# A change to a kernel

A Trainium2 kernel in Tile. Each change is traced through the code before it is run; then its result is given, and at the end why.

## The inputs

From the reference program:

~~~python
D_MODEL = 1024
BATCH = 1
SEQ = 128
DEPTH = 2
DEC_BATCH = 1
DEC_SEQ = 1024
PAST_LEN = 256
F32 = jnp.float32
GRID_W = 64
N_HEADS = 8
N_KV = 2
HEAD_DIM = 64
Q_GROUP = N_HEADS // N_KV
ATT_WIDTH = N_HEADS * HEAD_DIM
KV_WIDTH = N_KV * HEAD_DIM
ROPE_AXIS_DIM = HEAD_DIM // 2
ROPE_THETA = 10000.0
Q_BLOCK = 128
SC_WIDTH = D_MODEL - ATT_WIDTH
CONV_WIDTH = 3
C_HEADS = 8
C_DK = D_MODEL // C_HEADS
C_DV = D_MODEL // C_HEADS
C_WIDTH = C_HEADS * C_DK
CHUNK = 32
D_FF = 2816
N_ATTN_LAYERS = (DEPTH + 1) // 2
N_REC_LAYERS = DEPTH // 2
EVEN_IN_WIDTH = ATT_WIDTH + 2 * KV_WIDTH + 3 * SC_WIDTH
EVEN_SPLITS = (ATT_WIDTH, ATT_WIDTH + KV_WIDTH, ATT_WIDTH + 2 * KV_WIDTH,
               ATT_WIDTH + 2 * KV_WIDTH + SC_WIDTH, ATT_WIDTH + 2 * KV_WIDTH + 2 * SC_WIDTH)
ALPHA = (2 * DEPTH) ** 0.25
BETA = (8 * DEPTH) ** -0.25
EPS = 1e-6
kernel_name = 'hybrid_diffusion_prefix_trunk_step'
_drawn_inputs = setup_inputs
def setup_inputs(seed: int = 0) -> dict:
    key = jax.random.key(seed)
    ks = jax.random.split(key, 25)
    def nrm(idx, shape, scale):
        return jax.random.normal(ks[idx], shape, F32) * scale
    d_in = D_MODEL ** -0.5
    return {
        'x_prompt': nrm(0, (BATCH, SEQ, D_MODEL), 1.0),
        'x_sample': nrm(1, (DEC_BATCH, DEC_SEQ, D_MODEL), 1.0),
        'cache_k': nrm(2, (DEC_BATCH, N_ATTN_LAYERS, PAST_LEN, N_KV, HEAD_DIM), 1.0),
        'cache_v': nrm(3, (DEC_BATCH, N_ATTN_LAYERS, PAST_LEN, N_KV, HEAD_DIM), 1.0),
        'state_hgrn': nrm(4, (DEC_BATCH, N_REC_LAYERS, 2, C_HEADS, C_DK, C_DV), 0.5),
        'c': nrm(5, (DEC_BATCH, D_MODEL), 1.0),
        'c_ctx': nrm(6, (D_MODEL,), 1.0),
        'w_mod': nrm(7, (DEPTH, D_MODEL, 6 * D_MODEL), 0.5 * d_in),
        'b_mod': nrm(8, (DEPTH, 6 * D_MODEL), 0.02),
        'ln1_g': 1.0 + nrm(9, (DEPTH, D_MODEL), 0.02),
        'ln1_b': nrm(10, (DEPTH, D_MODEL), 0.02),
        'ln2_g': 1.0 + nrm(11, (DEPTH, D_MODEL), 0.02),
        'ln2_b': nrm(12, (DEPTH, D_MODEL), 0.02),
        'attn_w_in': nrm(13, (N_ATTN_LAYERS, D_MODEL, EVEN_IN_WIDTH), d_in),
        'attn_q_gain': 1.0 + nrm(14, (N_ATTN_LAYERS, HEAD_DIM), 0.02),
        'attn_k_gain': 1.0 + nrm(15, (N_ATTN_LAYERS, HEAD_DIM), 0.02),
        'sconv_w': nrm(16, (N_ATTN_LAYERS, CONV_WIDTH, SC_WIDTH), CONV_WIDTH ** -0.5),
        'attn_w_out': nrm(17, (N_ATTN_LAYERS, ATT_WIDTH + SC_WIDTH, D_MODEL), (ATT_WIDTH + SC_WIDTH) ** -0.5 * BETA),
        'hgrn_w_in': nrm(18, (N_REC_LAYERS, D_MODEL, 5 * C_WIDTH), d_in),
        'hgrn_lb_logits': nrm(19, (DEPTH, 2, C_WIDTH), 0.5),
        'hgrn_norm_g': 1.0 + nrm(20, (N_REC_LAYERS, C_DV), 0.02),
        'hgrn_w_out': nrm(21, (N_REC_LAYERS, C_WIDTH, D_MODEL), C_WIDTH ** -0.5 * BETA),
        'ffn_w_up': nrm(22, (DEPTH, D_MODEL, 2 * D_FF), d_in),
        'ffn_conv_w': nrm(23, (DEPTH, CONV_WIDTH, 2 * D_FF), CONV_WIDTH ** -0.5),
        'ffn_w_down': nrm(24, (DEPTH, D_FF, D_MODEL), D_FF ** -0.5 * BETA),
    }
def setup_inputs(seed=0):
    import zlib
    import numpy as np
    out = dict(_drawn_inputs(seed))
    spreads = {}
    factors = {'cache_k': 8.0,
     'cache_v': 8.0,
     'state_hgrn': 8.0,
     'attn_q_gain': 8.0,
     'attn_k_gain': 9.023,
     'hgrn_norm_g': 48.764}
    for name, (base, spread) in spreads.items():
        noise = np.random.default_rng([zlib.crc32(name.encode()), seed]).standard_normal(out[name].shape)
        drawn = base * np.exp(spread * noise) if base else spread * noise
        out[name] = jnp.asarray(drawn.astype(out[name].dtype))
    for name, factor in factors.items():
        out[name] = (out[name] * factor).astype(out[name].dtype)
    return out
~~~

## The kernel

This version passes the check below. Parts that the changes do not touch are left out, as marked.

~~~python
from contextlib import ExitStack
import numpy as np
import concourse.bass as bass
import concourse.tile as tile
from concourse import mybir
from concourse.masks import make_identity
F32 = mybir.dt.float32
F32R = mybir.dt.float32r
U8 = mybir.dt.uint8
I32 = mybir.dt.int32
AF = mybir.ActivationFunctionType
ALU = mybir.AluOpType
# ... lines 13 to 17 left out
D = 1024
KT = 8
NT = 9
NTOK = 1152
FF = 2816
NF = 22
# ... lines 24 to 28 left out
PW = 1160
# ... lines 30 to 39 left out
FGROUPS = [[0, 1], [2, 3, 4, 5], [6, 7, 8, 9], [10, 11, 12, 13], [14, 15, 16, 17], [18, 19, 20, 21]]
# ... lines 41 to 46 left out
FILL = {"arrays": 2, "level": 4, "state": 2, "out": 4}
# ... lines 48 to 55 left out
def build(tc, ins, outs, consts):
# ... lines 57 to 61 left out
    hp = ctx.enter_context(tc.tile_pool(name="hp", reuse_waits="tile", bufs=1))
    dp = ctx.enter_context(tc.tile_pool(name="dp", bufs=1, space=bass.MemoryType.DRAM))
# ... lines 64 to 195 left out
    def ln_stats(z, small, two=False):
        st = small.tile([P, 2, 6], F32, tag="bst", bufs=3, name="bst")
        mv = small.tile([P, 4], F32, tag="bmv", bufs=3, name="bmv")
        for hf in range(2):
            nc.vector.bn_stats(st[:, hf, :], z[:, hf * 512:(hf + 1) * 512])
# ... lines 201 to 381 left out
    mod_todo = [(0, f0) for f0 in range(2048, 6144, 512)] + [(1, 0)]
# ... lines 383 to 502 left out
    with ExitStack() as st:
# ... lines 504 to 507 left out
        for j in range(4):
# ... lines 509 to 513 left out
            mod_chunk(*mod_todo.pop(0), pd, "d")
# ... lines 515 to 522 left out
            if j < 3:
                mod_chunk(*mod_todo.pop(0), pd, "d")
# ... lines 525 to 531 left out
    with ExitStack() as st:
# ... lines 533 to 543 left out
        steps = pieces
# ... lines 545 to 627 left out
        def flip(i):
            g, kt = steps[i]
# ... lines 630 to 649 left out
        def values(i, now):
            g, kt = steps[i]
# ... lines 652 to 693 left out
        with tc.manual_schedule(engines={ET.PE, ET.Activation}):
            after = None
            PVL = 4
            total = len(steps)
# ... lines 698 to 729 left out
    xd = [dp.tile([NTOK, D], F32, name=f"xd{n}") for n in range(2)]
# ... lines 731 to 743 left out
    def out_projection():
# ... lines 745 to 750 left out
        def w_unit(n):
            hf, kk = n // 4, n % 4
            return wload(w_out[2 * kk * P:2 * (kk + 1) * P, hf * 512:(hf + 1) * 512]
# ... lines 754 to 772 left out
        def products(t, hf):
            o = oidx(t)
            if hf == 0:
                pss[t] = pd.tile([P, 2, 512], F32, tag="d", name="psd")
            for k in range(KT):
                w = units[4 * hf + k // 2]
                mm3(pss[t][:, hf, :], (rhsA[0].k(k, o, P), rhsA[1].k(k, o, P)),
# ... lines 780 to 782 left out
        for t in range(NT - 1, -1, -1):
# ... lines 784 to 788 left out
            for hf in range(t > 5, 2):
                products(t, hf)
# ... lines 791 to 813 left out
    def down_unit(l, u):
        w_dn = ins["ffn_w_down"][l].rearrange("(f p) d -> p f d", p=P)
        f0, hf = (0, u) if u < 2 else (2 + 4 * ((u - 2) // 4) + 2 * (u % 2), (u - 2) // 2 % 2)
        return w_dn[:, f0:f0 + 2, hf * 512:(hf + 1) * 512], 2, 512
    sraws = []
    def ffn_up(l, hT, mod_list, steps, y):
# ... lines 820 to 880 left out
        P0, NP = N0 // 2, NF
        NO = 7 * (NP - P0)
        wts, S, pr = {}, {}, {}
        def pair_raws(p):
            if p < NP:
# ... lines 886 to 939 left out
        for n in range(N0):
            if n == 0:
                for c in (2, 1, 0):
                    todo = steps.get(c - 1, [])
# ... lines 944 to 957 left out
            if n:
                conv(n - 1)
            if n + 3 < N0 + 2:
                raws[n + 3] = wraw(*up_cols(l, n + 3))
            if n + 2 < N0:
                ws[n + 2] = wsplit(*raws.pop(n + 2))
            if n == 0:
                for t in range(NT - 1, -1, -1):
                    nc.sync.dma_start(rows_of(xd[l], t), y[t])
                ypool["st"].close()
            if n == 1:
                fgs.close()
                tps = ExitStack()
                tp = tps.enter_context(tc.tile_pool(name=f"tp{l}", reuse_waits="tile", bufs=1, side="right"))
                for m in (1, 2, 4):
                    ts[m] = [tp.tile([P, 4, HW], F32R, tag=f"T{m}{q}", name=f"T{m}{q}") for q in range(2)]
                ts[3] = [hT[q].halves[0][:, :, HW:2 * HW] for q in range(2)]
                held = tp.tile([P, 4, HW], F32, tag="u", bufs=2, name="held")
            if 1 <= n <= 4:
                sums(n - 1)
        conv_sums(N0 - 1)
        for j in range(4):
            put(3, j, held[:, j, :], nc.gpsimd if j == 1 else nc.vector)
        conv_end(N0 - 1)
        first.close()
        pq = fs.enter_context(tc.tile_pool(name=f"pq{l}", reuse_waits="tile", bufs=4, space=PSUM))
        nc.sync.dma_start(sd[l][P0 - 1], cvs.pop(N0 - 1))
        old = None
        mod = mod_steps(mod_list, fp, lambda: pq.tile([P, 2, 512], F32, tag="q", name="psq")[:, 0, :])
        for p in range(P0, NP):
            last = p == NP - 1
            u = tp.tile([P, 4, HW], F32, tag="u", bufs=2, name="u")
            us = [u[:, 2 * x:2 * x + 2, :] for x in range(2)]
            e1 = fp.tile([P, HW], F32, tag="e1", name="e1")
            for q in range(7):
                o = 7 * (p - P0) + q
                operand(o + 4)
                if last and q == 2:
                    for x in range(2):
                        raws[x] = wraw(*down_unit(l, x))
                if last and q == 2:
                    for f in range(2):
                        raw = tp.tile([P, 4, HW], F32, tag=f"T2{f}", name="sraw").rearrange(
                            "p a b -> p (a b)")[:, :2 * HO]
                        nc.sync.dma_start(raw, sd[l][f][:, :2 * HO])
                        sraws.append(raw)
                if last and q == 4:
                    dws[0] = wsplit(*raws.pop(0))
                if last and q > 4:
                    split_s(l, q - 5, None)
                ps = pq.tile([P, 2, 512], F32, tag="q", name="psq")
                if old and q == 0:
                    old["t2"] = conv_first(p - 1, 1, old["us"][1])
                    conv_rest(p - 1, 1, old["us"][1], old["t2"])
                    old["t1"] = conv_first(p - 1, 0, old["us"][0])
                if old and q == 1:
                    nc.scalar.activation(old["t2"], old["t2"], AF.Silu)
                    conv_rest(p - 1, 0, old["us"][0], old["t1"])
                if old and q == 2:
                    nc.vector.tensor_tensor(old["t1"], old["t1"], old["t2"], op=ALU.mult)
                if old and q == 3:
                    keep(p - 1, old["t1"])
                    if p == P0 + 12:
                        gate_store(l, 5)
                product(o, ps)
                add = nc.vector.tensor_tensor
                b, e = ps[:, :, :HW // 2], two(e1)
                c11, c12, c21, c22 = (two(u[:, x, :]) for x in range(4))
                if q == 0:
                    nc.scalar.activation(e, b, AF.Copy)
                elif q == 1:
                    add(c12, e, b, op=ALU.add)
                elif q == 2:
                    add(c21, c12, b, op=ALU.add)
                elif q == 3:
                    add(c22, c21, b, op=ALU.add)
                    add(c12, c12, b, op=ALU.add)
                elif q == 4:
                    add(c11, e, b, op=ALU.add)
                elif q == 5:
# ... lines 1038 to 1044 stand in the diff
        t2 = conv_first(NP - 1, 1, us[1])
        conv_rest(NP - 1, 1, us[1], t2)
        t1 = conv_first(NP - 1, 0, us[0])
        nc.scalar.activation(t2, t2, AF.Silu)
        conv_rest(NP - 1, 0, us[0], t1)
        dws[1] = wsplit(*raws.pop(1))
        nc.vector.tensor_tensor(t1, t1, t2, op=ALU.mult)
        keep(NP - 1, t1)
        tps.close()
        fs.close()
        open_y(2 + l)
    def sraw(l, f, pool):
        raw = pool.tile([P, 2 * HO], F32, tag="sraw", bufs=2, name="sraw")
        nc.sync.dma_start(raw, sd[l][f][:, :2 * HO])
        return raw
    dws, parts = {}, {}
    def split_s(l, f, dw):
        gi = next(i for i, grp in enumerate(FGROUPS) if f in grp)
        n, a = f - FGROUPS[gi][0], gi % 2
        if n == 0:
            parts[gi] = [Halves([hp.tile([P, 4, PW], F32R, tag=f"h{q}{a}", name=f"s{q}{a}")]) for q in range(2)]
        raw = sraws.pop(0)
        hi, lo = (p.k(n, 0, 2 * HO) for p in parts[gi])
        nc.scalar.activation(hi, raw, AF.Copy)
        nc.vector.tensor_tensor(lo, raw, r32(hi), op=ALU.subtract)
        if dw and f + 2 < NF:
            sraws.append(sraw(l, f + 2, dw))
    def ffn_down(l, xsrc, mod_list, dw, tail, pre):
        with ExitStack() as st:
            lp = st.enter_context(tc.tile_pool(name=f"lp{l}", reuse_waits="tile", bufs=1))
            pl = st.enter_context(tc.tile_pool(name=f"plF{l}", reuse_waits="tile", bufs=2, space=PSUM))
            su = st.enter_context(ExitStack())
            pd = su.enter_context(tc.tile_pool(name=f"pdD{l}", reuse_waits="tile", bufs=6, space=PSUM))
            y = new_y()
            NU = NF
            us, raws = dws, {}
            def split_unit(u):
                us[u] = wsplit(*raws.pop(u), (lp, 3) if u in (5, 6, 7, 8, 12, 13, 14, 18, 19, 20) else None)
            def raw_unit(u):
                if u < NU:
                    raws[u] = wraw(*down_unit(l, u))
            def lbank():
                return pl.tile([P, 512], F32, tag="l", name="psl")
            def x1_tile():
                return lp.tile([P, D], F32, tag="xx", bufs=2, name="x1")
            rows = lp.tile([P, 2, D], F32, name="rows")
            def products(ps, gi, t, units):
                o = oidx(t)
                s, m = parts[gi], len(FGROUPS[gi])
                for n in range(m):
                    w = us[units[n // 2]]
                    mm3(ps, (s[0].k(n, o, P), s[1].k(n, o, P)), (w[0][:, n % 2, :], w[1][:, n % 2, :]),
                        n == 0, n == m - 1)
            later, xxs, gb = [], {}, None
            def x1_pair(n):
                if n < 18:
                    xx = x1_tile()
                    for a in range(2):
                        hf, t = (n + a) // 9, NT - 1 - (n + a) % 9
                        xxs[n + a] = xx[:, a * 512:(a + 1) * 512]
                        nc.sync.dma_start(xxs[n + a], rows_of(xsum, t)[:, hf * 512:(hf + 1) * 512])
            nf = 2
            raw_unit(2)
            raw_unit(3)
            while len(sraws) < 2:
                sraws.append(sraw(l, 2 + len(sraws), dw))
            gb = affine_rows(lp, l, 0)
            nc.scalar.activation(gb, gb, AF.Copy, scale=ALPHA)
            xsum = xh[1]
            def residual_of(t, gb):
                x = x1_tile()
                nc.sync.dma_start(x, rows_of(xsrc, t))
                yield
                yield
                for a, op in enumerate((ALU.mult, ALU.add)):
                    nc.gpsimd.tensor_tensor(x, x, gb[:, a, :], op=op)
                    yield
                yield
                nc.sync.dma_start(rows_of(xsum, t), x)
                yield
            stream = [s for t in range(NT - 1, -1, -1) for s in (residual_of(t, gb),) * 6]
            mod = mod_steps(mod_list, lp, lbank)
            for gi, grp in enumerate(FGROUPS[:-1]):
                for hf in range(2):
                    cols = slice(hf * 512, (hf + 1) * 512)
                    units = [hf] if gi == 0 else [4 * gi - 2 + 2 * hf, 4 * gi - 1 + 2 * hf]
                    nxt = [2, 3] if units == [1] else [] if gi == 0 else [units[0] + 2, units[0] + 3]
                    last = gi == len(FGROUPS) - 2
                    if last and hf:
                        nxt += [units[0] + 4]
                    for t in range(NT - 1, -1, -1):
                        ps = pd.tile([P, 512], F32, tag="d", name="psd")
                        products(ps, gi, t, units)
                        if gi == 0:
                            nc.scalar.activation(y[t][:, cols], ps, AF.Copy)
                        else:
                            nc.vector.tensor_tensor(y[t][:, cols], y[t][:, cols], ps, op=ALU.add)
                        if t in (8, 6, 3) and nxt:
                            u = nxt.pop(0)
                            split_unit(u)
                            raw_unit(u + 2)
                        if t in (7, 5, 4, 2) and nf < FGROUPS[gi + 1][-1] + 1 and (t > 3 or gi == 0):
                            if gi == 0 or nf < FGROUPS[gi + 1][0] + 2 * (hf + 1):
                                split_s(l, nf, dw)
                                nf += 1
                        if gi == 1 and t == 1 and hf == 0:
                            gate_load(l, 5, rows)
                        if gi == len(FGROUPS) - 3 and t == 1 and hf:
# ... lines 1153 to 1159 stand in the diff
                        if last:
                            yy = y[t][:, cols]
                            n = 9 * hf + NT - 1 - t
                            if n % 2 == 0:
                                x1_pair(n + 2)
                            nc.gpsimd.tensor_tensor(yy, yy, rows[:, cond_of(t), cols], op=ALU.mult)
                            later.append((yy, xxs.pop(n)))
                            if len(later) > 2:
                                a, b = later.pop(0)
                                nc.vector.tensor_tensor(a, a, b, op=ALU.add)
            for a, b in later:
                nc.vector.tensor_tensor(a, a, b, op=ALU.add)
            assert next(mod, None) is None
            su.close()
            pw = st.enter_context(tc.tile_pool(name=f"pwF{l}", reuse_waits="tile", bufs=3, space=PSUM))
            gi = len(FGROUPS) - 1
            todo, behind, end = [], [], None
            def settle(t):
                nonlocal behind
                if end:
                    end()
                for f in behind:
                    f()
                behind = tail(t, y, gb, x1_tile, lbank, lp, todo)
            for t in range(NT - 1, -1, -1):
                ps = pw.tile([P, 2, 512], F32, tag="w", name="psw")
                products(ps[:, 0, :], gi, t, [NU - 4, NU - 3])
                if t == NT - 1:
                    split_unit(NU - 1)
                else:
                    settle(t + 1)
                if todo:
                    todo.pop(0)()
                products(ps[:, 1, :], gi, t, [NU - 2, NU - 1])
                if todo:
                    todo.pop(0)()
                p2 = ps.rearrange("p a b -> p (a b)")
                nc.vector.tensor_tensor(p2, p2, rows[:, cond_of(t), :], op=ALU.mult)
                end = ln_sums(y[t], p2, lp)
                if t in pre:
                    pre[t]()
            settle(0)
            for f in behind:
                f()
            return y
    w0, later0 = [], []
    def tail0(t, y, gb, x1_tile, bank, lp, todo):
        if t == NT - 1:
            ln_scales(0, 1)
            state["h"] = tuple(Halves([hp.tile([P, 4, PW], F32R, tag=f"h{q}0", name=f"h{q}0"),
                                       parts[len(FGROUPS) - 1][q].halves[0]]) for q in range(2))
        if t % 3 == 0:
            c = t // 3
            fs = [lambda bank, tmp, k0=k0: ln_out(c, y[3 * c:3 * c + 3], 0, 1, bank, tmp, state["h"], hsegs(c, False),
                                                  (k0,)) for k0 in range(0, KT, 2)]
            if c == 2:
                state["tmp"] = lp.tile([P, 2, D], F32, tag="gb", name="hts"), 0
            def tmp():
                ts, n = state["tmp"]
                state["tmp"] = ts, 1 - n
                return ts[:, n, :768]
            n = (0, 3, 4)[c]
            later0.extend(fs[n:])
            now = [lambda f=f: f(bank, tmp) for f in fs[:n]]
            if c:
                todo.append(lambda: None)
            now[2:2] = [lambda: None] * (c == 2)
            todo += now
        return []
    state = {}
    region = ExitStack()
    region.enter_context(tc.manual_schedule(engines=ALL))
    open_y(0)
    y = new_y()
    prj = ExitStack()
# ... lines 1235 to 1241 stand in the diff
    def first_raw(n):
        w0.append(wraw(wcols(w_in, (0, 1024, 3072)[n]), KT, P))
    def first_split(n):
        w0[n] = wsplit(*w0[n], eng=nc.vector)
        if n == 0:
            first_raw(2)
    y = ffn_down(0, xd[0], mod_todo[4:7], dw, tail0, {7: lambda: (first_raw(0), first_raw(1)), 4: lambda: first_split(0),
                                       2: lambda: first_split(1), 0: lambda: first_split(2)})
    dwx.close()
    hT = state["h"]
    gpx, gsx, psx = ExitStack(), ExitStack(), ExitStack()
    gp = gpx.enter_context(tc.tile_pool(name="gp", reuse_waits="tile", bufs=1))
    gs = gsx.enter_context(tc.tile_pool(name="gs", reuse_waits="tile", bufs=1))
    pm = psx.enter_context(tc.tile_pool(name="pmG", reuse_waits="tile", bufs=2, space=PSUM))
    pp = psx.enter_context(tc.tile_pool(name="ppG", reuse_waits="tile", bufs=2, space=PSUM))
    psc = psx.enter_context(tc.tile_pool(name="pscG", reuse_waits="tile", bufs=4, space=PSUM))
    masks = gs.tile([P, 7, P], U8, name="masks")
    m32 = gp.tile([P, 4, NTOK], I32, tag="X", name="m32").rearrange("p a b -> p (a b)")[:, :7 * P].rearrange(
        "p (a b) -> p a b", b=P)
    nc.sync.dma_start(m32, consts["masks"])
    ng = colB[:, 108:109]
    w_out = ins["hgrn_w_out"][0]
    shared = {}
    def persistent(name, shape):
        if name not in shared:
            shared[name] = gp.tile(shape, F32, tag=name, name=name)
        return shared[name]
    def chunk_steps(w, evac, c):
        ps = pp.tile([P, 512], F32, tag="p", name="psp")
        a = c * 384
        for k in range(KT):
            mm3(ps[:, :384], (w[0][:, k, :], w[1][:, k, :]),
                (hT[0].k(k, a, 384), hT[1].k(k, a, 384)), k == 0, k == KT - 1)
            if k == KT - 1:
                evac(c, ps[:, :384])
            yield True
    def pmt():
        return pm.tile([P, 512], F32, tag="m", name="psm")
    def pst():
        return psc.tile([P, 512], F32, tag="s", name="pss")
    def wtile(name):
        return gp.tile([P, 384], F32, tag="w", bufs=8, name=name)
    KBF, QAB, QAF, KBB = range(4)
    def scan_ap(X, a0, a1, c0, n, h):
        base = X[:, a0, c0:c0 + n]
        return bass.AP(base.tensor, base.offset,
                       [list(base.ap[0]), [2 * h, n // (2 * h)], [(a1 - a0) * NTOK + h, 2], [1, h]])
    def colsof(c):
        return slice(c * 384, (c + 1) * 384)
    def t3(ap):
        return ap.rearrange("p (a b) -> p a b", b=P)
    class Head:
        def __init__(self, h):
            self.h = h
            self.q = {}
            self.kk = {}
            self.km = {}
            self.done = set()
        def ev_f(self, dr):
            def ev(c, ps):
                if not hasattr(self, "fb"):
                    self.fb = gs.tile([P, 2, NTOK], F32, tag="fb", name="fb")
                col = dr * KT + self.h
                f = self.fb[:, dr, colsof(c)]
                nc.scalar.activation(f, ps, AF.Sigmoid)
                nc.scalar.activation(f, f, AF.Identity, bias=lbc[:, 0, col:col + 1], scale=lbc[:, 1, col:col + 1])
            return ev
        def ev_q(self, c, ps):
            self.q[c] = gp.tile([P, 384], F32, tag="q", bufs=3, name="q")
            nc.scalar.activation(self.q[c], ps, AF.Copy)
        def ev_i(self, c, ps):
            V = persistent("V", [P, NT, P])
            iT = wtile("iT")
            nc.scalar.activation(iT, ps, AF.Copy)
            def later():
                assert self.h == 0 or c in heads[self.h - 1].done
                pt = pmt()
                for q3 in range(3):
                    nc.tensor.transpose(pt[:, q3 * P:(q3 + 1) * P], iT[:, q3 * P:(q3 + 1) * P], ident)
                nc.scalar.activation(V[:, 3 * c:3 * c + 3, :].rearrange("p a b -> p (a b)"), pt[:, :384], AF.Copy)
            soon.append(later)
        def ev_g(self, c, ps):
            sg = persistent("sg", [P, NTOK])
            nc.scalar.activation(sg[:, colsof(c)], ps, AF.Silu)
            if self.h == 7:
                og_load(c)
        def begin(self):
            self.X = persistent("X", [P, 4, NTOK])
            self.sT = persistent("sT", [P, NT, P])
            self.T128 = gp.tile([P, 2, NT], F32, tag="T128", bufs=2, name="T128")
# ... lines 1332 to 1448 left out
    def og_load(c, a=0, n=EARLY):
        nc.sync.dma_start(r32(hT[1].ks(a, n, c * 384, 384)), ogd[a:a + n, :, colsof(c)].rearrange("h p n -> p h n"))
        if a == 0:
            late.append((at["steps"] + 8, lambda: og_split(c, a, n, nc.vector)))
# ... lines 1453 to 1481 left out
    at = {"steps": 0}
# ... lines 1483 to 1487 left out
    def projections():
# ... lines 1489 to 1503 left out
        late.append((at["steps"] + 2, rest))
        yield from early()
    def early():
        for t in range(NT - 1, -1, -1):
            pss = [pp.tile([P, 512], F32, tag="p", name="pse") for _ in range(2)]
            for h in range(EARLY):
                w = flat(wts[NS + h])
                for hf, ps in enumerate(pss):
                    cols = slice(hf * 512, (hf + 1) * 512)
# ... lines 1513 to 1520 left out
    def fill(n):
        for _ in range(n):
            for job in [job for job in late if job[0] <= at["steps"]]:
                late.remove(job)
                job[1]()
            at["steps"] += 1
            next(todo, None)
    def upto(e):
        fill(max(0, end_of(e) - at["steps"]))
# ... lines 1530 to 1578 left out
    mod = mod_steps(mod_todo[7:11], rp, pst)
# ... lines 1580 to 1595 left out
    for h in range(8):
# ... lines 1597 to 1600 left out
        steps = end_of(pq(h + 1)) - 6 * FILL["state"] if nh else end_of(pg(7))
        steps -= at["steps"]
        items = [(lv, c) for lv in range(7) for c in (2, 1, 0)]
        hd.mixed_keys(*items[0])
        for n, e in enumerate(items):
# ... lines 1606 to 1610 left out
            fill(steps * (n + 1) // 21 - steps * n // 21)
# ... lines 1612 to 1697 left out
    def recurrence_out():
# ... lines 1699 to 1713 left out
        for t in range(NT - 1, -1, -1):
# ... lines 1715 to 1719 left out
            for hf in range(2):
                cols = slice(hf * 512, (hf + 1) * 512)
                for h in range(EARLY, 8):
                    w = units[h]
                    mm3(ps[:, hf, :], (hT[0].k(h, t * P, P), hT[1].k(h, t * P, P)), (w[0][:, cols], w[1][:, cols]),
                        h == EARLY, h == 7)
                if hf == 0 and end:
# ... lines 1727 to 1731 left out
                if hf and todo and t < 2:
# ... lines 1733 to 1745 left out
    steps = {0: recurrence_out()}
# ... lines 1747 to 1753 left out
    ffn_up(1, hT, mod_todo[11:], steps, y)
    dwx = ExitStack()
    dw = dwx.enter_context(tc.tile_pool(name="dw1", reuse_waits="tile", bufs=1))
    ffn_down(1, xd[1], [], dw, tail1, {})
# ... lines 1758 to 1802 left out
~~~

## The check

Each version is built for the chip and then run in the instruction-level simulator with its race detector on. The run must end, and the outputs must be finite and agree with the reference within bounds. A version can fail by a data race, a semaphore race, a deadlock, NaN or inf, wrong values, a read of memory that it has not written, or a refusal by the build. The simulator fills memory that was never written with NaN and refuses most reads of bytes that still belong to an earlier tile. Tile gives a tile its slot at its first write; tiles of one tag take their slots in the order in which the code first writes them, while other ready work may be reordered; a deadlock over slots is found when the kernel is built. The race detector takes semaphore waits and drains, with what follows from them, as order. Queue order serves between TensorE's matmuls and transposes, except in the row-tile case below; on another engine it does not order a compute instruction's write after an earlier compute instruction's read, whatever the distance. It also counts as data races, when nothing orders them, two engines on one PSUM bank and 32-partition quadrant, reads included; two matmuls from different row tiles of one tiling mode into one bank and quadrant; and two Pool instructions in which different Q7 cores both read or both write the same 16 partitions, the cores being counted from each operand's start partition. A wait on an engine's compute instruction covers its earlier compute instructions. Most reads of SBUF or PSUM bytes last written under another tensor's name are refused, padding included.

## Change 1, to the kernel above

~~~diff
--- before.py
+++ after.py
@@ -1038,7 +1038,7 @@
                     add(c21, c21, b, op=ALU.add)
                 elif q == 6:
                     add(c12, c12, b, op=ALU.add)
-                if o % 3 == 1 and p < NP - 1:
+                if o % 4 == 1 and p < NP - 1:
                     next(mod, None)
             old = {"us": us}
         assert next(mod, None) is None
@@ -1153,7 +1153,7 @@
                             x1_pair(0)
                         if gi and stream:
                             next(stream.pop(0))
-                        if gi and (t + hf) % 2:
+                        if gi and ((t + hf) % 2 or t == 0):
                             next(mod, None)
                         if last and l and t == 8 and hf == 0:
                             gb = affine_rows(lp, l, 1)
@@ -1235,7 +1235,7 @@
     steps = {0: out_projection()}
     prj.close()
     mod_todo += [(1, f0) for f0 in range(512, 6144, 512)]
-    ffn_up(0, rhsA, mod_todo[:4], steps, y)
+    ffn_up(0, rhsA, mod_todo[:3], steps, y)
     dwx = ExitStack()
     dw = dwx.enter_context(tc.tile_pool(name="dw0", reuse_waits="tile", bufs=1))
     w_in = ins["hgrn_w_in"][0]
~~~

### Trace

1. The diff, in order.
 - Hunk 1: in `ffn_up`, `next(mod, None)` moves from `o % 3 == 1` to `o % 4 == 1`. It touches the pace of the modulation steps and the `q` banks of `pq`.
 - Hunk 2: in `ffn_down`, the step condition gains `or t == 0`. It touches the pace there and the `l` banks of `pl`.
 - Hunk 3: `ffn_up(0, ...)` takes `mod_todo[:3]` in place of `mod_todo[:4]`. It touches which modulation chunks are made.

2. Hunk 1, the count. `NO = 7 * (NP - P0)`, and steps run for p < 21, so o goes from 0 to 7*(21 - P0) - 1. The old residue met about a third of these (o = 1, 4, 7), the new one a quarter (o = 1, 5, 9). Can the list be left unfinished, so that `assert next(mod, None) is None` fires? For layer 0 the list shrinks from 4 to 3, the same ratio as the calls. For layer 1, `mod_todo[11:]` is unchanged and gets fewer calls; its length comes in step 4. N0 and the steps per chunk are in lines left out.

3. Hunk 2, the count. Calls are made for gi = 1 to 4, two halves, nine t.
 - Old, hf = 0: t = 7, 5, 3, 1, four calls. Old, hf = 1: t = 8, 6, 4, 2, 0, five calls. That is 9 per group, 36 in all.
 - New: hf = 0 gains t = 0, hf = 1 already had it. That is 10 per group, 40 in all.
 More calls cannot leave a list unfinished, and `next(mod, None)` on an exhausted generator does nothing. For layer 1 the list is `[]`. The extra trip uses the same `lbank()` allocation from the two-buffer `pl`, so no new name or shape appears. The pace closes.

4. Hunk 3, the list. `mod_todo = [(0, f0) for f0 in range(2048, 6144, 512)] + [(1, 0)]` has 8 + 1 = 9 entries. The loop over j pops once each trip and once more when j < 3: 4 + 3 = 7. The printed pops leave (0, 5632) and (1, 0). Then `mod_todo += [(1, f0) for f0 in range(512, 6144, 512)]` adds 11, giving 13:
 0 (0,5632), 1 (1,0), 2 (1,512), 3 (1,1024), 4 (1,1536), 5 (1,2048), 6 (1,2560), 7 to 10 (1,3072) to (1,4608), 11 (1,5120), 12 (1,5632).
 `mod_todo[11:]` therefore holds two entries, against three in layer 0 at the same reduced pace, which closes the layer 1 question of step 2.

5. Does another consumer pick up index 3? The slices are `mod_todo[:3]` in `ffn_up(0)`, `mod_todo[4:7]` in `ffn_down(0)`, `mod_todo[7:11]` in the recurrence and `mod_todo[11:]` in `ffn_up(1)`. The `ffn_down(0, xd[0], mod_todo[4:7], ...)` line lies outside every hunk. Before, 0-3, 4-6, 7-10 and 11-12 covered all 13. Now 0-2, 4-6, 7-10 and 11-12 cover 12. Index 3, chunk (1, 1024), is in none. Both asserts still hold, since each checks only its own generator. The build therefore has no printed reason to stop.

6. Who reads chunk (1, 1024)? `w_mod` has six blocks of 1024 per layer, so columns 1024 to 1535 of layer 1 are the first half of its second block. `tail0` at t = 8 calls `ln_scales(0, 1)`, and `ln_out(..., 0, 1, ...)` then makes `state["h"]`, which becomes `hT`, the moving operand of every layer 1 projection. That is the norm leading into layer 1's first half, the place where the first blocks of layer 1's modulation are used. The bodies of `ln_scales` and the store of a chunk are left out.

7. What do those bytes hold? No remaining printed call produces this chunk, and no earlier printed pop reaches it. If its place is filled only by the chunk's own step, the read meets unwritten bytes, which the simulator fills with NaN. If the bias already stood there, values would be finite and wrong; the printed lines do not settle that. The missing producer is certain on every schedule.

8. Weighing. The pace changes of hunks 1 and 2 show no fault. The fourth entry was dropped from one slice without being added to the next, so `ln_scales(0, 1)` is expected to read modulation columns that nobody wrote. The forecast is a read of unwritten memory, with NaN downstream as its other face and wrong values less likely.

Verdict before the run: it reads memory that it has not written, or goes out of bounds (chance of passing: 4 in 100).

### Result

The version read memory that it had not written, or went out of bounds.

~~~text
RuntimeError: Attempt to read data for sbuf tensor mods_79 (id: 13) accessed memory that's partially uninitialized
~~~

## Trying a fix

Step 5 found it: index 3, chunk (1, 1024), falls between `mod_todo[:3]` and `mod_todo[4:7]`. The tensor `mods_79` in the message is likely the modulation store, partially uninitialized there. Hunk 3 needs its counterpart: `ffn_down(0, ...)` must take `mod_todo[3:7]`, before `tail0` reads.

~~~diff
--- before.py
+++ after.py
@@ -1246,5 +1246,5 @@
         if n == 0:
             first_raw(2)
-    y = ffn_down(0, xd[0], mod_todo[4:7], dw, tail0, {7: lambda: (first_raw(0), first_raw(1)), 4: lambda: first_split(0),
+    y = ffn_down(0, xd[0], mod_todo[3:7], dw, tail0, {7: lambda: (first_raw(0), first_raw(1)), 4: lambda: first_split(0),
                                        2: lambda: first_split(1), 0: lambda: first_split(2)})
     dwx.close()
~~~

The slices again cover all 13 chunks, and the chunk is made before `su.close()` and the first `tail0`. The new risk is the count: `ffn_down` has 40 calls for 4 chunks, ten each, where 36 served 3. If a chunk needs more than ten steps, the assert fires; the left-out body of `mod_steps` decides. Hunk 2's extra calls match a fourth chunk, so a pass is likely. Chance of passing: 88 in 100.

The patched version passed the check.

The pass confirms that `mod_todo[3:7]` supplies the missing chunk and that 40 calls finish four chunks. It does not show whether 36 would, so hunk 2 is not proven necessary, and the patched version was not run on a chip. The patch cures the fault and keeps all three hunks. Ending the first slice at `[:4]` again would also cover index 3, but it takes back hunk 3. With hunk 1 kept, the fewer calls in `ffn_up(0, ...)` would then have to finish four chunks, and that was not run. The reading of the named tensor as the modulation store was a guess at left-out lines.

## Why change 1 failed

For most reads, every byte must be written before it is read; that rule is the checker's, and the message shows it for this read of `mods`. Before the change, each slice of `mod_todo` began where the one before it ended, and that alone protected the read, since each assert checks only its own generator. A chip would be harmed too (not run): by the printed code nothing computes these columns, so layer 1 would be modulated by leftover bytes.

The trace in hindsight. The forecast was right, and by the real cause. Step 5 decided it. Recounted, the 36 and 40 calls of step 3 and the list in step 4 hold.

Step 6 has one phrase that is too wide, "the moving operand of every layer 1 projection": `recurrence_out` passes `hT[0].k(h, t * P, P)` before the weights, where `chunk_steps` passes the weights first, so there it is likely the stationary operand; the body of `mm3` is left out. The finding does not rest on it.

Steps 6 and 7 leaned on the left-out bodies of `ln_scales` and the chunk store. The message settles step 7's doubt: the bytes were unwritten, with no bias already standing there. The patched version's pass settles that the slower pace of hunk 1 still finishes both `ffn_up` lists.

To carry over. When a change moves the end of one slice of a shared work list, write out the indices that all the slices cover and check that the next slice starts where this one ends. Asserts that each generator is exhausted do not catch an entry that no slice holds.
